# A change to a kernel

A Trainium2 kernel in raw Bass. Each change is traced through the code before it is run; then its result is given, and at the end why.

## The inputs

From the reference program:

~~~python
D_MODEL = 1024
BATCH = 1
SEQ = 1024
DEPTH = 2
N_META = 16
HEAD_DIM = 64
N_Q_HEADS = 16
N_KV_HEADS = 4
Q_PER_KV = N_Q_HEADS // N_KV_HEADS
D_ATTN = N_Q_HEADS * HEAD_DIM
D_KV = N_KV_HEADS * HEAD_DIM
WINDOW = 128
BLOCK = 128
ROPE_THETA = 10000.0
ATTN_SCALE = HEAD_DIM ** -0.5
NEG_INF = -1e30
D_SSM = D_MODEL // 2
SSM_GROUP = 16
N_SSM_GROUPS = D_SSM // SSM_GROUP
SSM_STATE = 64
DT_MIN = 1e-3
DT_MAX = 1e-1
D_FF = 4 * D_MODEL
RMS_EPS = 1e-6
D_IN = D_SSM + D_ATTN + 2 * D_KV + 2 * D_MODEL
kernel_name = "hybrid_s5_swa_sink_gated_block"
_drawn_inputs = setup_inputs
def setup_inputs(seed: int = 0) -> dict:
    key = jax.random.key(seed)
    ks = jax.random.split(key, 24)
    f32 = jnp.float32
    def nrm(k, shape, std):
        return std * jax.random.normal(k, shape, f32)
    G, N, C = N_SSM_GROUPS, SSM_STATE, SSM_GROUP
    a_im_init = math.pi * jnp.arange(N, dtype=f32)[None, None, :]
    return {
        "x": nrm(ks[0], (BATCH, SEQ, D_MODEL), 1.0),
        "meta_tokens": nrm(ks[1], (N_META, D_MODEL), 1.0),
        "norm_mix_pre": 1.0 + nrm(ks[2], (DEPTH, D_MODEL), 0.02),
        "norm_mix_post": 1.0 + nrm(ks[3], (DEPTH, D_MODEL), 0.02),
        "norm_mlp_pre": 1.0 + nrm(ks[4], (DEPTH, D_MODEL), 0.02),
        "norm_mlp_post": 1.0 + nrm(ks[5], (DEPTH, D_MODEL), 0.02),
        "w_in": nrm(ks[6], (DEPTH, D_MODEL, D_IN), D_MODEL ** -0.5),
        "ssm_a_re": -0.5 + nrm(ks[7], (DEPTH, G, N), 0.01),
        "ssm_a_im": a_im_init + nrm(ks[8], (DEPTH, G, N), 0.01),
        "ssm_log_dt": jax.random.uniform(ks[9], (DEPTH, G), f32, math.log(DT_MIN), math.log(DT_MAX)),
        "ssm_b_re": nrm(ks[10], (DEPTH, G, N, C), (2.0 * C) ** -0.5),
        "ssm_b_im": nrm(ks[11], (DEPTH, G, N, C), (2.0 * C) ** -0.5),
        "ssm_c_re": nrm(ks[12], (DEPTH, G, C, N), 0.5),
        "ssm_c_im": nrm(ks[13], (DEPTH, G, C, N), 0.5),
        "ssm_d": nrm(ks[14], (DEPTH, G, C), 1.0),
        "w_glu": nrm(ks[15], (DEPTH, D_SSM, D_SSM), D_SSM ** -0.5),
        "b_glu": nrm(ks[16], (DEPTH, D_SSM), 0.01),
        "attn_sinks": nrm(ks[17], (DEPTH, N_Q_HEADS), 0.5),
        "w_o_ssm": nrm(ks[18], (DEPTH, D_SSM, D_MODEL), D_SSM ** -0.5),
        "w_o_attn": nrm(ks[19], (DEPTH, D_ATTN, D_MODEL), D_ATTN ** -0.5),
        "w_out": nrm(ks[20], (DEPTH, D_MODEL, D_MODEL), D_MODEL ** -0.5),
        "w_up": nrm(ks[21], (DEPTH, D_MODEL, D_FF), D_MODEL ** -0.5),
        "w_down": nrm(ks[22], (DEPTH, D_FF, D_MODEL), D_FF ** -0.5),
    }
def setup_inputs(seed=0):
    import zlib
    import numpy as np
    out = dict(_drawn_inputs(seed))
    spreads = {}
    factors = {'norm_mix_post': 3.07,
     'norm_mlp_pre': 8.975,
     'norm_mlp_post': 9.74,
     'ssm_a_re': 64.0,
     'b_glu': 8.0,
     'attn_sinks': 8.0}
    for name, (base, spread) in spreads.items():
        noise = np.random.default_rng([zlib.crc32(name.encode()), seed]).standard_normal(out[name].shape)
        drawn = base * np.exp(spread * noise) if base else spread * noise
        out[name] = __import__('jax').numpy.asarray(drawn.astype(out[name].dtype))
    for name, factor in factors.items():
        out[name] = (out[name] * factor).astype(out[name].dtype)
    return out
~~~

## The kernel

This version passes the check below. Parts that the changes do not touch are left out, as marked.

~~~python
from contextlib import ExitStack
import numpy as np
import concourse.bass as bass
from concourse import mybir
P = 128
D = 1024
SEQ = 1024
NMETA = 16
DEPTH = 2
KD = D // P
L = SEQ + NMETA
NC3 = 3
CW = 348
LP = NC3 * CW
# ... lines 15 to 22 left out
CT = 8
NCH = L // CT
SEG, RUN = 13, 10
assert SEG * RUN == NCH and (SEG - 1) % 3 == 0 and (RUN - 1) % 3 == 0
NB = 4
DFF = 4 * D
EPS = 1e-6
# ... lines 30 to 33 left out
S_U, S_Q, S_K, S_V, S_G = 0, 4, 12, 14, 16
S_OA, S_GLU, S_OS, S_OUT, S_FF = 32, 40, 44, 52, 60
STRIPS = 124
A_PER, B_PER = 73, 55
A_INIT, B_INIT = 4, 4
# ... lines 39 to 43 left out
ds = bass.ds
# ... lines 45 to 52 left out
def b_use(s):
    if s < 16:
        return (s - 1) // 2
    if s < 60:
        return 8 + (s - 33) // 2
    return 23 + (s - 61) // 2
EVF, EVH = 16, 48
A_PRE1, A_POST1, B_PRE2, A_POST2 = 0, 39, 22, 72
def build(nc, x, meta, norms, w_in, a_re, a_im, log_dt, b_re, b_im, c_re, c_im, d_skip, w_glu, b_glu, sinks,
          w_o_ssm, w_o_attn, w_out, w_up, w_down, cos_t, sin_t, mask_t, mask0_t, ident_t, out):
    with ExitStack() as ctx:
# ... lines 64 to 66 left out
        TL = KD * LP
        HH, HL = at("h_hi", [P, KD, LP], 0, F32R), at("h_lo", [P, KD, LP], TL, F32R)
        XO = at("x_old", [P, KD, LP], TL)
        BH, BL = at("b_hi", [P, KD, LP], 2 * TL, F32R), at("b_lo", [P, KD, LP], 3 * TL, F32R)
        X, XR = at("x_res", [P, KD, LP], 4 * TL), at("z2_split", [P, KD, LP], 4 * TL, F32R)
# ... lines 72 to 83 left out
        MT = at("m_tiles", [P, 4, LP], M1)
# ... lines 85 to 99 left out
        QY = at("qy", [P, KD, LP], 2 * TL)
# ... lines 101 to 114 left out
        nv, ny, nt, rstd = (at(f"n_{k}", [P, LP], 2 * TL + i * LP) for i, k in enumerate(("v", "y", "t", "rstd")))
# ... lines 116 to 131 left out
        PA = ctx.enter_context(nc.psum_tensor("ps_a", [P, 3, 512], F32))
        PB = ctx.enter_context(nc.psum_tensor("ps_b", [P, 3, 512], F32))
# ... lines 134 to 140 left out
        xd = dram("x_spill", (KD, P, LP))
        gd = dram("gate_spill", (16, P, LP))
        ud = dram("u_spill", (512, CT, NCH))
        yd = dram("y_spill", (512, CT, NCH))
        def sem(name):
            return ctx.enter_context(nc.semaphore(name))
# ... lines 147 to 151 left out
        strip_done = sem("strip_done")
        free_a = sem("free_a")
        free_b = sem("free_b")
        init_tr = sem("init_tr")
        x_ready = sem("x_ready")
        sq_ready = sem("sq_ready")
# ... lines 158 to 163 stand in the diff
        h_ready = sem("h_ready")
        mix_sq = sem("mix_sq")
        mix_acc = sem("mix_acc")
        xo_loaded = sem("xo_loaded")
        post_scaled = sem("post_scaled")
        x_stored = sem("x_stored")
# ... lines 170 to 183 left out
        pt_act = sem("pt_act")
        pt_dve = sem("pt_dve")
        pv_done = sem("pv_done")
        y_out = sem("y_out")
        m0_done = [sem(f"meta_{k}") for k in ("scores", "max", "exp", "p", "tr", "pt", "pv", "y")]
        g_stored = sem("g_stored")
# ... lines 190 to 203 left out
        y_stored = sem("y_stored")
        yr_loaded = sem("yr_loaded")
        ys_hi = sem("ys_hi")
        ys_ready = sem("ys_ready")
# ... lines 208 to 213 left out
        ev_hi = sem("ev_hi")
        z2_ready = sem("z2_ready")
        mg_ready = sem("mg_ready")
        hid_ready = sem("hid_ready")
        relu_done = sem("relu_done")
        acc_done = sem("acc_done")
        passed = sem("passed")
# ... lines 221 to 234 left out
        def v3(t):
            return t.rearrange("p (c w) -> p c w", c=NC3)
        def pset(s):
            return PA if a_use(s) is not None else PB
        @block.sync
        def _(sp):
# ... lines 241 to 251 left out
            sp.dma_start(WRAW[:, 0, :, :], W["w_in"][0:D, 0:P].rearrange("(k p) c -> p k c", p=P)).then_inc(w_loaded[0], 16)
            with sp.Fori(0, DEPTH) as l:
                S = l * STRIPS
                def strip(s, par, rows, row0, col0, ks):
                    sp.wait_ge(w_split, s + 1)
                    sp.sem_inc(passed, 1)
# ... lines 258 to 284 left out
                sp.sem_inc(passed, 1)
                coef_loads(l * NB)
                def attention_loads(i, last=False):
# ... lines 288 to 290 left out
                    sp.wait_ge(y_stored, 128 * b + 128)
                    sp.sem_inc(passed, 1)
# ... lines 293 to 297 left out
                    sp.sem_inc(passed, 1)
# ... lines 299 to 314 left out
                def x_old(t, strips_done, j):
                    sp.wait_ge(strip_done, S + strips_done + 2)
                    sp.wait_ge(x_stored, 16 * ((1 + j) * KD + 16 * l))
                    sp.sem_inc(passed, 1)
# ... lines 319 to 339 left out
        def _(pe):
# ... lines 341 to 345 left out
            for k in range(KD):
                ps, fr = (PA, free_a) if k % 2 == 0 else (PB, free_b)
# ... lines 348 to 361 left out
            with pe.Fori(0, DEPTH) as l:
                S, A, B = l * STRIPS, l * A_PER + A_INIT, l * B_PER + B_INIT
# ... lines 364 to 369 left out
                def ksteps(ps, par, ks, rh, rl, k0, total, waits=None):
                    for k in ks:
                        if waits:
                            waits(k)
                        for t, (w, r) in enumerate(((WHI, rh), (WHI, rl), (WLO, rh))):
                            for c in range(NC3):
                                mm = pe.matmul(ps[:, c, 0:CW], w[:, par, k, :], r[:, k0 + k, c * CW:(c + 1) * CW],
                                               start=(k == 0 and t == 0), stop=(k == total - 1 and t == 2))
                    return mm
                def take(s_static, s, i2):
                    pe.wait_ge(w_split, S + s + 3)
                    if a_use(s_static) is not None:
                        pe.wait_ge(free_a, A + a_use(s_static) + i2 + 1)
                    else:
                        pe.wait_ge(free_b, B + b_use(s_static) + i2 + 1)
                def strips(s0, n, total, rh, rl, extra=0, waits=None):
                    with pe.Fori(0, n // 2) as i:
                        for par in range(2):
                            take(s0 + par, extra * 16 + s0 + 2 * i + par, i + extra * 8)
                            ksteps(pset(s0 + par), par, range(total), rh, rl, 0, total, waits).then_inc(strip_done, 1)
                strips(S_U, 14, KD, HH, HL, waits=lambda k: pe.wait_ge(h_ready, l * 16 + k + 1))
                for par in range(2):
                    take(S_V + par, S_V + par, 0)
                    ps = pset(S_V + par)
# ... lines 394 to 400 left out
                    mm.then_inc(strip_done, 1)
                pe.wait_ge(stage_qk, l * 9 + 1)
                pe.wait_ge(free_b, B + 8 + 1)
                pe.sem_inc(passed, 1)
# ... lines 405 to 410 left out
                pe.sem_inc(passed, 1)
# ... lines 412 to 417 left out
                pe.sem_inc(passed, 1)
# ... lines 419 to 434 left out
                def transposes(un, ev=None):
# ... lines 436 to 441 left out
                    pe.wait_ge(y_out, un + 1)
                    pe.transpose(PO[:, 256:384], pm_sb[:, :, :].rearrange("p a b -> p (a b)"), ident[:, :]).then_inc(tr_done, 1)
                def pv(un, kv):
                    pe.wait_ge(pt_act, un + 1)
                    pe.wait_ge(pt_dve, un + 1)
# ... lines 447 to 453 left out
                def banks_free(un):
                    pe.wait_ge(stt_done, 4 * un + 6)
                    pe.wait_ge(pt_act, un)
                    pe.wait_ge(pt_dve, un)
                    pe.sem_inc(passed, 1)
# ... lines 459 to 489 left out
                def s5_c(b):
                    pe.wait_ge(s5_scan, b + 1)
                    pe.wait_ge(toe_loaded, 128 * (b + 1))
                    pe.sem_inc(passed, 1)
# ... lines 494 to 502 left out
                pe.sem_inc(passed, 1)
                def attention(i, first=False):
                    b = l * NB + i
                    for u8 in range(8):
# ... lines 507 to 513 left out
                        if u8 % 2 == 0:
                            pe.wait_ge(w_split, S + S_G + gi + 4 * i + 3)
                            pe.wait_ge(free_a, A + 9 + gi + 4 * i + 1)
                            ksteps(PA, gi % 2, range(0, 4), HH, HL, 0, KD)
                        else:
                            ksteps(PA, gi % 2, range(4, 8), HH, HL, 0, KD).then_inc(strip_done, 1)
                        if u8 == 0:
                            s5_a0(b, un)
                        elif u8 == 1 and not first:
# ... lines 523 to 525 left out
                            s5_a(b, un)
                        elif u8 == 4:
                            s5_b(b, un)
                        if not (first and u8 == 0):
                            pv(un - 1, (kv - 1) % NKV)
                        transposes(un, ev.get(u8) if u8 else None)
                attention(0, first=True)
# ... lines 533 to 543 stand in the diff
                strips(S_OUT, 8, KD, BH, BL, waits=lambda k: pe.wait_ge(mg_ready, l * KD + k + 1))
                post_stats(A_POST1, 8)
                take(S_FF, S_FF, 0)
                pe.wait_ge(free_b, B + B_PRE2 + 1)
                for k in range(KD):
                    pe.wait_ge(h_ready, l * 16 + 8 + k + 1)
                    mm = ksteps(PA, 0, [k], HH, HL, 0, KD)
                    if k == KD - 1:
                        mm.then_inc(strip_done, 1)
                    pe.wait_ge(sq_ready, l * 16 + 8 + k + 1)
                    for c in range(NC3):
                        mm = pe.matmul(PB[:, c, 0:CW], ones[:, :], sqr[:, k % 2, c * CW:(c + 1) * CW],
                                       start=(k == 0), stop=(k == KD - 1))
                    mm.then_inc(sq_used, 1)
                def quarter(q, first=False):
                    if first:
                        take(S_FF + 1, S_FF + 1, 0)
                        ksteps(PB, 1, range(KD), HH, HL, 0, KD).then_inc(strip_done, 1)
                        strips(S_FF + 2, 6, KD, HH, HL)
                    else:
                        strips(S_FF, 8, KD, HH, HL, extra=q)
                    strips(S_FF + 8, 8, KD, BH, BL, extra=q,
                           waits=lambda k: pe.wait_ge(hid_ready, l * 32 + q * 8 + k + 2))
# ... lines 567 to 570 left out
                pe.wait_ge(free_a, A + A_PER + 1)
                pre_stats(l * 16 + 16)
            A, B = DEPTH * A_PER + A_INIT, DEPTH * B_PER + B_INIT
            pe.wait_ge(x_ready, 16 * DEPTH + 1)
            for n in range(NBLK):
                ps, fr, u0 = (PA, free_a, A) if n % 2 == 0 else (PB, free_b, B)
# ... lines 577 to 582 left out
        def _(act):
            for k in range(2):
                act.sem_inc(u_stored[k], 16)
            act.sem_inc(g_stored, 16)
            def w_high(s, par):
                s2 = s[1]
                act.wait_ge(w_loaded[par], 16 * (s2 + 1))
                act.wait_ge(strip_done, s[0] + 1)
                act.activation(WHI[:, par, :, :], WRAW[:, par, :, :], ACT.Copy).then_inc(w_hi, 1)
            w_high((0, 0), 0)
            act.wait_ge(const_loaded, 16 * 14)
            act.activation(bgluh[:, :, :], bglu[:, :, :], ACT.Copy, scale=0.5)
            act.wait_ge(pool_init, 1)
            for k in range(KD):
                ps, fr = (PA, free_a) if k % 2 == 0 else (PB, free_b)
                act.wait_ge(init_tr, k + 1)
                act.activation(X[:, k, NMETA:L].rearrange("p (c w) -> p c w", c=2), ps[:, 0:2, :], ACT.Copy)
                act.activation(X[:, k, 0:NMETA], ps[:, 2, 0:NMETA], ACT.Copy).then_inc(fr, 1)
                act.wait_ge(fr, k // 2 + 2)
                act.drain()
                act.dma_start(xd[k], X[:, k, :]).then_inc(x_stored, 16)
            def square(k, q0):
                act.wait_ge(sq_used, q0 + k + 1)
                act.activation(sqr[:, k % 2, :], X[:, k, :], ACT.Square).then_inc(sq_ready, 1)
            for k in range(KD):
                square(k, 0)
            with act.Fori(0, DEPTH) as l:
                S, S2 = l * STRIPS, l * (STRIPS // 2)
                A, B = l * A_PER + A_INIT, l * B_PER + B_INIT
                def nxt(s, i):
# ... lines 613 to 624 stand in the diff
                with act.Fori(0, 2) as i:
                    for par in range(2):
                        nxt(S_U + par, i)
                        act.wait_ge(strip_done, S + S_U + par + 2 * i + 3)
                        act.activation(v3(ut[:, :]), pset(par)[:, :, 0:CW], ACT.Copy).then_inc(freed(par), 1)
                        act.drain()
                        act.wait_ge(u_stored[par], 16 * (2 * l + i) + 16)
                        act.activation(ust[:, par, :, :], ut[:, 0:L].rearrange("p (j t) -> p t j", t=CT),
                                       ACT.Copy).then_inc(u_copied, 1)
# ... lines 634 to 639 left out
                act.activation(T2p[:, 16:32], T1p[:, 112:128], ACT.Sin, scale=-1.0, bias=float(np.pi / 2)).then_inc(s5_e[1], 1)
                with act.Fori(0, 5) as i:
                    for par in range(2):
                        nxt(S_Q + par, i)
                        act.wait_ge(strip_done, S + S_Q + par + 2 * i + 3)
                        act.wait_ge(rope_done, l * 10 + 2 * i + par + 1)
                        for qd in range(4):
                            o, r = 32 * qd, 32 * (qd ^ 1)
                            act.activation(v3(rot[o:o + 32, :]), pset(par)[r:r + 32, :, 0:CW], ACT.Copy).then_inc(rot_ready, 1)
                act.wait_ge(pool_init, l * 5 + 6)
                for par in range(2):
                    nxt(S_V + par, 0)
                    act.wait_ge(strip_done, S + S_V + par + 3)
                    ps = pset(par)
# ... lines 654 to 657 left out
                    mm.then_inc(freed(par), 1)
# ... lines 659 to 676 left out
                act.activation(pt_sb[0:NMETA, 0, 0:2, :], PT[0][0:NMETA, 0:256].rearrange("p (a b) -> p a b", a=2),
                               ACT.Copy).then_inc(m0_done[5], 1)
                act.wait_ge(m0_done[6], l + 1)
                def s5_outputs(i):
# ... lines 681 to 688 left out
                    for t in range(CT):
                        act.dma_start(yd[ds(i * P, P), t, :].rearrange("(g c) j -> c g j", g=8),
                                      Uch[CG * t:CG * t + CG, :, :]).then_inc(y_stored, 16)
                def attention(i, first=False, last=False):
                    b = l * NB + i
                    for u8 in range(8):
# ... lines 695 to 707 left out
                        else:
                            act.wait_ge(strip_done, S + S_G + gi + 4 * i + 3)
                            act.wait_ge(g_stored, 16 * (l * 16 + 4 * i + gi) + 16)
                            act.activation(v3(gst[:, :]), PA[:, :, 0:CW], ACT.Tanh, scale=0.5).then_inc(free_a, 1)
                            act.wait_ge(free_a, A + 9 + gi + 4 * i + 2)
                            act.dma_start(gd[ds(4 * i + gi, 1), :, :].rearrange("o p w -> p (o w)"), gst[:, :]).then_inc(g_stored, 16)
                        if u8 == 0:
                            act.wait_ge(s5_pe, 3 * b + 1)
                            for ri in range(2):
                                for g2 in range(2):
                                    src = PS[0][NS * g2:NS * g2 + NS, ri * P:(ri + 1) * P].rearrange(
                                        "q (p g c) -> q p g c", p=4, g=2)[:, :, g2, :]
                                    mm = act.activation(Cc[NS * g2:NS * g2 + NS, :, ri, :], src, ACT.Copy,
                                                        scale=1.0 - 2.0 * ri)
# ... lines 722 to 724 left out
                        elif u8 == 3:
                            act.wait_ge(s5_pe, 3 * b + 2)
                            for hf in range(2):
                                act.activation(Gs[0:CG, hf::2, :],
                                               PT[hf][0:CG, :].rearrange("p (a b) -> p a b", a=4), ACT.Copy)
                            act.activation(Min[:, :, :, :].rearrange("q p r w -> q (p r w)").rearrange("q (c w) -> q c w", c=2),
                                           PB[:, 0:2, :], ACT.Copy).then_inc(s5_ev, 1)
                        elif u8 == 4:
                            act.wait_ge(s5_pe, 3 * b + 3)
                            for p in (2, 3, 0, 1):
                                mm = act.activation(St[:, p, :, 1:NCH + 1], BK4[p][:, 0:2 * NCH].rearrange(
                                    "p (a b) -> p a b", a=2), ACT.Copy)
                            mm.then_inc(s5_ev, 1)
                        if kv == 0:
                            act.wait_ge(pv_done, un + 1)
                            act.activation(vst[:, :, :], Vb[:, ds(2 * i + u8 // 4, 2), :], ACT.Copy)
                        act.wait_ge(tr_done, un + 2)
                        act.activation(pt_sb[:, 0, :, :], PT[0].rearrange("p (a b) -> p a b", a=4), ACT.Copy)
                        for g in range(4):
                            mm = act.activation(ptm_sb[32 * g:32 * g + 32, g, :], PO[32 * g:32 * g + 32, 256:384], ACT.Copy)
                        mm.then_inc(pt_act, 1)
                stage(0)
                attention(0, first=True)
# ... lines 748 to 762 stand in the diff
                    act.wait_ge(ge[2], l * 4 + i + 1)
# ... lines 764 to 769 stand in the diff
                        act.wait_ge(strip_done, S + S_GLU + par + 2 * i + 3)
                        act.activation(v3(MT[:, 2, :]), pset(par)[:, :, 0:CW], ACT.Tanh, scale=0.5,
                                       bias=bgluh[:, ds(l, 1), ds(2 * i + par, 1)].rearrange("p a b -> p (a b)")
                                       ).then_inc(freed(par), 1)
                        act.wait_ge(ev_f, l * EVF + 4 + 2 * i + par + 1)
                        act.activation(XR[:, ds(2 * i + par, 1), :], MT[:, 3:4, :], ACT.Copy, scale=0.25).then_inc(ev_hi, 1)
                with act.Fori(0, 4) as i:
                    for par in range(2):
                        nxt(S_OS + par, i)
                        act.wait_ge(ev_f, l * EVF + 8 + 2 * i + par + 1)
                        act.activation(BH[:, ds(2 * i + par, 1), :], MT[:, 3:4, :], ACT.Copy, scale=0.5).then_inc(ev_hi, 1)
                act.wait_ge(mg_ready, l * KD + KD)
                act.sem_inc(passed, 1)
                with act.Fori(0, 4) as i:
                    for par in range(2):
                        nxt(S_OUT + par, i)
                        act.wait_ge(strip_done, S + S_OUT + par + 2 * i + 3)
                        act.wait_ge(mix_acc, l * 16 + 2 * i + par + 1)
# ... lines 788 to 810 stand in the diff
                            if last:
                                t = 2 * i + par
                                if par == 0:
                                    act.wait_ge(free_a, A + a_use(S_FF + 8) + 8 * q + i + 2)
                                else:
# ... lines 816 to 825 stand in the diff
                    act.dma_start(xd[k], X[:, k, :]).then_inc(x_stored, 16)
            for n in range(NBLK):
                act.wait_ge(out_tr, n + 1)
                if n >= 2:
                    act.wait_ge(out_stored[n % 2], 16 * (n // 2))
                ps, fr, u0 = (PA, free_a, DEPTH * A_PER + A_INIT) if n % 2 == 0 else (PB, free_b, DEPTH * B_PER + B_INIT)
                act.activation(OT[:, n % 2, :].rearrange("p (c w) -> p c w", c=2), ps[:, 0:2, :], ACT.Copy).then_inc(fr, 1)
# ... lines 833 to 837 left out
            act.wait_ge(g_stored, 16 * (16 * DEPTH) + 16)
            act.wait_ge(y_stored, 128 * NB * DEPTH + 128)
# ... lines 840 to 842 left out
        def _(dve):
            dve.sem_inc(w_split, 2)
            dve.sem_inc(free_a, 1)
            dve.sem_inc(free_b, 1)
            dve.sem_inc(rope_done, 1)
            dve.sem_inc(stt_done, 2)
            dve.sem_inc(y_out, 1)
            dve.sem_inc(hid_ready, 1)
            dve.sem_inc(pv_done, 1)
            def w_low(s, par):
                dve.wait_ge(w_hi, s + 1)
                dve.tensor_tensor(WLO[:, par, :, :], WRAW[:, par, :, :], WHI[:, par, :, :].bitcast(F32),
                                  ALU.subtract).then_inc(w_split, 1)
            def split_low(lo, src, hi, scale, done):
                dve.scalar_tensor_tensor(out=lo, in0=src, scalar=scale, in1=hi.bitcast(F32), op0=ALU.mult,
                                         op1=ALU.subtract).then_inc(done, 1)
            w_low(0, 0)
            dve.wait_ge(const_loaded, 16 * 14)
            with dve.Fori(0, DEPTH) as l:
                S = l * STRIPS
                A, B = l * A_PER + A_INIT, l * B_PER + B_INIT
# ... lines 864 to 869 stand in the diff
                    dve.drain()
                    dve.tensor_tensor(nt[:, :], nt[:, :], ny[:, :], ALU.mult)
                    dve.drain()
                    dve.scalar_tensor_tensor(out=rstd, in0=nt[:, :], scalar=1.5, in1=ny[:, :], op0=ALU.add, op1=ALU.mult)
                    dve.drain()
# ... lines 875 to 881 stand in the diff
                        if k < KD:
                            dve.scalar_tensor_tensor(out=X[:, k, :], in0=X[:, k, :], scalar=gain(gi, k), in1=rstd[:, :],
                                                     op0=ALU.mult, op1=ALU.mult).then_inc(post_scaled, 1)
                        if pre is not None and k >= lag:
# ... lines 886 to 892 stand in the diff
                        dve.drain()
                    if k < KD:
                        dve.scalar_tensor_tensor(out=nx[:, k % 2, :], in0=X[:, k, :], scalar=gain(0, k), in1=rstd[:, :],
                                                 op0=ALU.mult, op1=ALU.mult).then_inc(hx_ready, 1)
                    if k > 0:
                        dve.wait_ge(hx_hi, l * 16 + k)
                        split_low(HL[:, k - 1, :], nx[:, (k - 1) % 2, :], HH[:, k - 1, :], 1.0, h_ready)
                with dve.Fori(0, 2) as i:
                    for par in range(2):
                        w_low(S + S_U + par + 1 + 2 * i, (par + 1) % 2)
                dve.wait_ge(tab_loaded, 64 * (l + 1))
                dve.sem_inc(passed, 1)
                def rope(par, i, s0, tile, dst):
                    w_low(S + s0 + par + 1 + 2 * i, (par + 1) % 2)
                    dve.drain()
                    dve.wait_ge(rot_ready, 4 * (l * 10 + tile + 1))
                    dve.tensor_tensor(v3(rt1[:, :]), pset(par)[:, :, 0:CW], v3(cosb[:, :]), ALU.mult).then_inc(freed(par), 1)
# ... lines 910 to 946 left out
                dve.tensor_copy(QY[:, :, 0:NMETA], PO[:, 0:P].rearrange("p (t q) -> p t q", t=KD)).then_inc(m0_done[7], 1)
                def y_store(un, kv, n):
                    dve.wait_ge(pv_done, un + 2)
                    dve.tensor_copy(QY[:, 2 * kv:2 * kv + 2, ds(NMETA + n * P, P)],
                                    PO[:, 0:256].rearrange("p (a b) -> p a b", a=2)).then_inc(y_out, 1)
                def attention(i, first=False):
                    for u8 in range(8):
# ... lines 954 to 984 left out
                        if not (first and u8 == 0):
                            y_store(un - 1, (kv - 1) % NKV, 2 * i + (u8 - 1) // NKV)
                        dve.wait_ge(tr_done, un + 2)
                        dve.tensor_copy(pt_sb[:, 1, :, :], PT[1].rearrange("p (a b) -> p a b", a=4)).then_inc(pt_dve, 1)
                attention(0, first=True)
                with dve.Fori(1, NB) as i:
                    attention(i)
                y_store(l * 32 + 31, NKV - 1, NBLK - 1)
# ... lines 993 to 1000 stand in the diff
                        dve.wait_ge(strip_done, S + S_OA + t + 3)
                        dve.wait_ge(gate_loaded[par], 16 * (l * 8 + i + 1))
# ... lines 1003 to 1009 stand in the diff
                    dve.wait_ge(ge[0], l * 4 + i + 1)
                    dve.tensor_scalar(MT[:, 2, 0:L], MT[:, 2, 0:L], 0.044715, 1.0, ALU.mult, ALU.add)
                    dve.drain()
                    dve.tensor_tensor(tk(MT[:, 2, 0:L]), tk(MT[:, 2, 0:L]), yr, ALU.mult).then_inc(ge[2], 1)
                    dve.wait_ge(ge[3], l * 4 + i + 1)
                    dve.scalar_tensor_tensor(out=xz, in0=tk(MT[:, 3, 0:L]), scalar=1.0, in1=yr,
# ... lines 1016 to 1021 stand in the diff
                        w_low(S + S_GLU + par + 1 + 2 * i, (par + 1) % 2)
                        dve.drain()
                        if par == 0:
                            dve.wait_ge(free_a, A + a_use(S_GLU) + i + 2)
                        else:
                            dve.wait_ge(free_b, B + b_use(S_GLU + 1) + i + 2)
                        dve.scalar_tensor_tensor(out=MT[:, 3:4, :], in0=MT[:, 2:3, :], scalar=1.0, in1=X[:, ds(4 + k, 1), :],
                                                 op0=ALU.add, op1=ALU.mult).then_inc(ev_f, 1)
                        dve.wait_ge(ev_hi, l * EVH + 4 + k + 1)
                        split_low(XR[:, ds(4 + k, 1), :], MT[:, 3:4, :], XR[:, ds(k, 1), :], 0.25, z2_ready)
                with dve.Fori(0, 4) as i:
                    for par in range(2):
                        t = 2 * i + par
                        w_low(S + S_OS + par + 1 + 2 * i, (par + 1) % 2)
                        dve.wait_ge(strip_done, S + S_OS + t + 3)
                        dve.wait_ge(gate_loaded[par], 16 * (l * 8 + 4 + i + 1))
                        dve.scalar_tensor_tensor(out=v3(MT[:, 2, :]), in0=v3(MT[:, par, :]), scalar=1.0,
                                                 in1=pset(par)[:, :, 0:CW], op0=ALU.add, op1=ALU.mult).then_inc(freed(par), 1)
                        dve.drain()
                        dve.tensor_tensor(MT[:, 3:4, :], MT[:, 2:3, :], QY[:, ds(t, 1), :], ALU.add).then_inc(ev_f, 1)
                        dve.wait_ge(ev_hi, l * EVH + 8 + t + 1)
                        split_low(BL[:, ds(t, 1), :], MT[:, 3:4, :], BH[:, ds(t, 1), :], 0.5, mg_ready)
# ... lines 1044 to 1064 stand in the diff
                        for par in range(2):
                            t = 2 * i + par
                            w_low(S + S_FF + 8 + par + 1 + 2 * i + 16 * q, (par + 1) % 2)
# ... lines 1068 to 1073 stand in the diff
            def await_(s, v):
                pool.wait_ge(s, v)
                pool.sem_inc(passed, 1)
            pool.sem_inc(mix_acc, 1)
            pool.sem_inc(x_ready, 1)
            pool.sem_inc(y_stored, 128)
            pool.memset(ones[:, :], 1.0)
            pool.memset(X[:, :, L:LP], 0.0)
            pool.drain()
            pool.sem_inc(pool_init, 1)
# ... lines 1084 to 1090 left out
            with pool.Fori(0, DEPTH) as l:
                await_(h_ready, l * 16 + 8)
                await_(x_stored, 16 * (KD + 16 * l))
# ... lines 1094 to 1105 left out
                await_(s5_coef, 64 * (l + 1))
# ... lines 1107 to 1127 left out
                pool.sem_inc(s5_e[0], 1)
                await_(s5_e[1], l + 1)
# ... lines 1130 to 1191 left out
                await_(rope_done, l * 10 + 11)
                for k in range(2):
                    await_(u_stored[k], 16 * (2 * l + 2) + 16)
# ... lines 1195 to 1203 left out
                def input_matrices(i):
                    b, pr = l * NB + i, ds(4 * i, 4)
                    await_(b_loaded, 112 * (b + 1))
# ... lines 1207 to 1213 left out
                    pool.sem_inc(s5_min, 1)
                def batch(i):
                    b, pr = l * NB + i, ds(4 * i, 4)
                    await_(s5_ev, 3 * b + 1)
                    if not isinstance(i, int) or i > 0:
                        await_(s5_out, b)
# ... lines 1220 to 1223 left out
                    pool.sem_inc(s5_w, 1)
                    await_(s5_ev, 3 * b + 2)
# ... lines 1226 to 1231 left out
                    await_(s5_ev, 3 * b + 3)
# ... lines 1233 to 1254 left out
                        for k in range(3):
                            step(at_r(ds(3 * r3 + k, 1), 1, SEG), at_r(ds(RUN - 1, 1), 0, SEG - 1), ds(3 * r3 + k + 1, 1), SEG - 1)
                    pool.sem_inc(s5_scan, 1)
                input_matrices(0)
                with pool.Fori(0, NB - 1) as i:
                    batch(i)
                    await_(toe_loaded, 128 * (l * NB + i + 1))
                    input_matrices(i + 1)
                batch(NB - 1)
                await_(y_stored, 128 * NB * (l + 1) + 128)
                await_(y_out, l * 32 + 33)
                for k in range(4):
                    pool.dma_start(X[:, k, 0:L], yd[k * P:(k + 1) * P, :, :].rearrange("c t j -> c (t j)")).then_inc(yr_loaded, 16)
                await_(g_stored, 16 * 16 * (l + 1) + 16)
                def gate(t, par):
                    pool.dma_start(MT[:, par:par + 1, :], gd[ds(t, 1), :, :].rearrange("o p w -> p o w")).then_inc(gate_loaded[par], 16)
                A, B = l * A_PER + A_INIT, l * B_PER + B_INIT
                for par in range(2):
                    gate(8 + par, par)
                with pool.Fori(1, 4) as i:
                    for par in range(2):
                        await_(free_a if par == 0 else free_b,
                                     (A + a_use(S_OA) if par == 0 else B + b_use(S_OA + 1)) + i + 1)
                        gate(8 + 2 * i + par, par)
                for par in range(2):
                    await_(free_a if par == 0 else free_b,
                                 (A + a_use(S_OA) if par == 0 else B + b_use(S_OA + 1)) + 4 + 1)
                    gate(par, par)
                with pool.Fori(1, 4) as i:
                    for par in range(2):
                        await_(free_a if par == 0 else free_b,
                                     (A + a_use(S_OS) if par == 0 else B + b_use(S_OS + 1)) + i + 1)
                        gate(2 * i + par, par)
                await_(mg_ready, l * KD + KD)
                for j in range(2):
                    if j == 1:
                        await_(h_ready, l * 16 + 16)
                        await_(sq_ready, l * 16 + 16)
                        await_(x_stored, 16 * (2 * KD + 16 * l))
                        pool.memset(X[:, :, :], 0.0).then_inc(acc_done, 1)
                        await_(relu_done, l * 32 + 32)
                    pool.memset(MT[:, 0, :], 0.0)
                    pool.drain()
                    with pool.Fori(0, KD) as t:
                        await_(mix_sq, l * 16 + 8 * j + t + 1)
                        tt(MT[:, 0, :], MT[:, 0, :], MT[:, 1, :], ALU.add).then_inc(mix_acc, 1)
                        pool.drain()
                    for k in range(KD):
                        await_(xo_loaded, 16 * (l * 16 + j * 8 + k + 1))
                        await_(post_scaled, l * 16 + j * 8 + k + 1)
                        tt(X[:, k, :], X[:, k, :], XO[:, k, :], ALU.add).then_inc(x_ready, 1)
# ... lines 1306 to 1308 left out
def shape_constants():
# ... lines 1310 to 1312 left out
    cos[:, :L] = np.tile(np.cos(ang), (4, 1))
# ... lines 1314 to 1341 left out
~~~

## The check

Each version is built for the chip and then run in the instruction-level simulator with its race detector on. The run must end, and the outputs must be finite and agree with the reference within bounds. A version can fail by a data race, a semaphore race, a deadlock, NaN or inf, wrong values, a read of memory that it has not written, or a refusal by the build. The simulator fills memory that was never written with NaN and refuses most reads of bytes that still belong to an earlier tile.

## Change 1, to the kernel above

~~~diff
--- before.py
+++ after.py
@@ -158,6 +158,7 @@
         sq_used = sem("sq_used")
         stat_done = sem("stat_done")
         var_done = sem("var_done")
+        ln_done = sem("ln_done")
         rs0_done = sem("rs0_done")
         hx_ready = sem("hx_ready")
         hx_hi = sem("hx_hi")
@@ -533,11 +534,17 @@
                 with pe.Fori(1, NB) as i:
                     attention(i)
                 pv(l * 32 + 31, NKV - 1)
+                strips(S_OA, 2, KD, HH, HL, waits=lambda k: pe.wait_ge(ys_ready, l * KD + k + 1))
+                pe.wait_ge(free_b, B + b_use(S_OA + 1) + 2)
+                pe.wait_ge(pt_act, l * 32 + 32)
+                pe.wait_ge(pt_dve, l * 32 + 32)
                 s5_c(l * NB + NB - 1)
+                take(S_OA + 2, S_OA + 2, 0)
+                ksteps(PA, 0, range(KD), HH, HL, 0, KD).then_inc(strip_done, 1)
                 pe.wait_ge(s5_out_ev, NB * (l + 1))
-                pe.wait_ge(y_out, l * 32 + 33)
-                pe.sem_inc(passed, 1)
-                strips(S_OA, 8, KD, HH, HL, waits=lambda k: pe.wait_ge(ys_ready, l * KD + k + 1))
+                take(S_OA + 3, S_OA + 3, 0)
+                ksteps(PB, 1, range(KD), HH, HL, 0, KD).then_inc(strip_done, 1)
+                strips(S_OA + 4, 4, KD, HH, HL)
                 zl = BL[:, 4:8, :]
                 strips(S_GLU, 4, 4, BL, zl, waits=lambda k: pe.wait_ge(z_ready, l * 4 + k + 1))
                 strips(S_OS, 8, 4, XR, XR[:, 4:8, :], waits=lambda k: pe.wait_ge(z2_ready, l * 4 + k + 1))
@@ -613,12 +620,12 @@
                     w_high((S + s + 1 + 2 * i, S2 + (s + 1) // 2 + i), (s + 1) % 2)
                 def freed(s):
                     return free_a if a_use(s) is not None else free_b
-                def rsqrt0(freed, n):
-                    act.wait_ge(freed, n + 2)
-                    act.activation(ny[:, :], nv[:, :], ACT.Ln)
+                def rsqrt0(sums, n, ps):
+                    act.wait_ge(sums, n)
+                    act.activation(v3(ny[:, :]), ps[:, :, 0:CW], ACT.Ln, scale=1.0 / D, bias=EPS).then_inc(ln_done, 1)
                     act.drain()
                     act.activation(ny[:, :], ny[:, :], ACT.Exp, scale=-0.5).then_inc(rs0_done, 1)
-                rsqrt0(free_a, A + A_PRE1)
+                rsqrt0(sq_used, l * 16 + KD + 2, PA)
                 for k in range(KD):
                     act.wait_ge(hx_ready, l * 8 + k + 1)
                     act.activation(HH[:, k, :], nx[:, k % 2, :], ACT.Copy).then_inc(hx_hi, 1)
@@ -748,15 +755,14 @@
                 with act.Fori(1, NB - 1) as i:
                     attention(i)
                 attention(NB - 1, last=True)
+                act.wait_ge(strip_done, S + 31 + 3)
+                for k in range(KD):
+                    act.wait_ge(y_out, l * 32 + 30 + k // 2)
+                    act.activation(HH[:, k, :], QY[:, k, :], ACT.Copy).then_inc(ys_hi, 1)
+                for par in range(2):
+                    nxt(S_OA + par, 0)
                 s5_outputs(NB - 1)
-                act.wait_ge(strip_done, S + 31 + 3)
-                act.wait_ge(y_out, l * 32 + 33)
-                act.sem_inc(passed, 1)
-                with act.Fori(0, KD) as k:
-                    act.activation(HH[:, ds(k, 1), :], QY[:, ds(k, 1), :], ACT.Copy).then_inc(ys_hi, 1)
-                with act.Fori(0, 4) as i:
-                    for par in range(2):
-                        nxt(S_OA + par, i)
+                def gelu(i):
                     act.wait_ge(yr_loaded, 64 * (l + 1))
                     act.activation(MT[:, 2, 0:L].rearrange("p (j t) -> p j t", t=CT),
                                    X[:, ds(i, 1), 0:L].rearrange("p o (t j) -> p (o j) t", t=CT), ACT.Square).then_inc(ge[0], 1)
@@ -764,6 +770,11 @@
                     act.activation(MT[:, 3, 0:L], MT[:, 2, 0:L], ACT.Tanh, scale=0.7978845608028654).then_inc(ge[3], 1)
                     act.wait_ge(ev_f, l * EVF + i + 1)
                     act.activation(BL[:, ds(i, 1), :], X[:, ds(4 + i, 1), :], ACT.Copy, scale=0.5).then_inc(ev_hi, 1)
+                with act.Fori(1, 4) as i:
+                    for par in range(2):
+                        nxt(S_OA + par, i)
+                    gelu(i - 1)
+                gelu(3)
                 with act.Fori(0, 2) as i:
                     for par in range(2):
                         nxt(S_GLU + par, i)
@@ -788,23 +799,30 @@
                         act.activation(v3(MT[:, 1, :]), pset(par)[:, :, 0:CW], ACT.Square).then_inc(mix_sq, 1)
                         act.activation(X[:, ds(2 * i + par, 1), :].rearrange("p o (c w) -> p (o c) w", c=NC3),
                                        pset(par)[:, :, 0:CW], ACT.Copy).then_inc(freed(par), 1)
-                rsqrt0(free_a, A + A_POST1)
+                nxt(S_FF, 0)
+                rsqrt0(stat_done, l * 2 + 1, PA)
                 for k in range(KD):
                     act.wait_ge(x_ready, l * 16 + k + 2)
                     act.activation(HH[:, k, :], X[:, k, :], ACT.Identity,
                                    scale=gains[:, ds(l, 1), 2, k:k + 1].rearrange("p a b -> p (a b)")).then_inc(hx_hi, 1)
                     square(k, l * 16 + 8)
                     act.dma_start(xd[k], X[:, k, :]).then_inc(x_stored, 16)
-                rsqrt0(free_b, B + B_PRE2)
-                def mlp(q, last):
-                    with act.Fori(0, 4) as i:
+                rsqrt0(sq_used, l * 16 + 8 + KD + 2, PB)
+                def up_strip(q, par, i):
+                    act.wait_ge(relu_done, l * 32 + q * 8 + 2 * i + par + 1)
+                    act.wait_ge(hid_ready, l * 32 + q * 8 + 2 * i + par + 1)
+                    act.activation(MT[:, 3, :], MT[:, 2, :], ACT.Square)
+                    act.drain()
+                    act.activation(BH[:, ds(2 * i + par, 1), :], MT[:, 3:4, :], ACT.Copy).then_inc(ev_hi, 1)
+                def mlp(q, first=False, last=False):
+                    if first:
+                        up_strip(0, 0, 0)
+                        nxt(S_FF + 1, 0)
+                        up_strip(0, 1, 0)
+                    with act.Fori(int(first), 4) as i:
                         for par in range(2):
                             nxt(S_FF + par, i + 8 * q)
-                            act.wait_ge(relu_done, l * 32 + q * 8 + 2 * i + par + 1)
-                            act.wait_ge(hid_ready, l * 32 + q * 8 + 2 * i + par + 1)
-                            act.activation(MT[:, 3, :], MT[:, 2, :], ACT.Square)
-                            act.drain()
-                            act.activation(BH[:, ds(2 * i + par, 1), :], MT[:, 3:4, :], ACT.Copy).then_inc(ev_hi, 1)
+                            up_strip(q, par, i)
                     with act.Fori(0, 4) as i:
                         for par in range(2):
                             nxt(S_FF + 8 + par, i + 8 * q)
@@ -816,10 +834,11 @@
                                     act.wait_ge(free_b, B + b_use(S_FF + 9) + 8 * q + i + 2)
                                 act.wait_ge(mix_acc, l * 16 + 8 + t + 1)
                                 act.activation(MT[:, 1:2, :], X[:, ds(t, 1), :], ACT.Square).then_inc(mix_sq, 1)
-                with act.Fori(0, 3) as q:
-                    mlp(q, False)
-                mlp(3, True)
-                rsqrt0(free_a, A + A_POST2)
+                mlp(0, first=True)
+                with act.Fori(1, 3) as q:
+                    mlp(q)
+                mlp(3, last=True)
+                rsqrt0(stat_done, l * 2 + 2, PA)
                 for k in range(KD):
                     act.wait_ge(x_ready, l * 16 + 8 + k + 2)
                     square(k, l * 16 + 16)
@@ -864,6 +883,7 @@
                 def freed(s):
                     return free_a if a_use(s) is not None else free_b
                 def rsqrt(ps, freed, r, rstd):
+                    dve.wait_ge(ln_done, l * 4 + r + 1)
                     dve.tensor_scalar(v3(nv[:, :]), ps[:, :, 0:CW], 1.0 / D, EPS, ALU.mult, ALU.add).then_inc(freed, 1)
                     dve.wait_ge(rs0_done, l * 4 + r + 1)
                     dve.scalar_tensor_tensor(out=nt[:, :], in0=nv[:, :], scalar=-0.5, in1=ny[:, :], op0=ALU.mult, op1=ALU.mult)
@@ -875,7 +895,6 @@
                 def gain(i, k):
                     return gains[:, ds(l, 1), i, k:k + 1].rearrange("p a b -> p (a b)")
                 def post_norm(j, gi, r, pre=None):
-                    dve.wait_ge(stat_done, l * 2 + j + 1)
                     rsqrt(PA, free_a, r, rstd[:, :])
                     lag = 3
                     for k in range(KD + (lag if pre is not None else 0)):
@@ -886,7 +905,6 @@
                             t = k - lag
                             dve.wait_ge(hx_hi, l * 16 + 8 + t + 1)
                             split_low(HL[:, t, :], X[:, t, :], HH[:, t, :], gain(pre, t), h_ready)
-                dve.wait_ge(sq_used, l * 16 + KD + 2)
                 rsqrt(PA, free_a, 0, rstd[:, :])
                 for k in range(KD + 1):
                     if k > 1:
@@ -993,8 +1011,7 @@
                 with dve.Fori(0, KD) as k:
                     dve.wait_ge(ys_hi, l * KD + k + 1)
                     split_low(HL[:, ds(k, 1), :], QY[:, ds(k, 1), :], HH[:, ds(k, 1), :], 1.0, ys_ready)
-                dve.memset(X[:, 4:8, L:LP], 0.0)
-                with dve.Fori(0, 4) as i:
+                def m1(i):
                     for par in range(2):
                         w_low(S + S_OA + par + 1 + 2 * i, (par + 1) % 2)
                         t = 2 * i + par
@@ -1003,7 +1020,7 @@
                         dve.scalar_tensor_tensor(out=QY[:, ds(t, 1), :].rearrange("p o (c w) -> p (o c) w", c=NC3),
                                                  in0=v3(MT[:, par, :]), scalar=1.0, in1=pset(par)[:, :, 0:CW],
                                                  op0=ALU.add, op1=ALU.mult).then_inc(freed(par), 1)
-                    dve.wait_ge(yr_loaded, 64 * (l + 1))
+                def gelu(i):
                     yr = X[:, ds(i, 1), 0:L].rearrange("p o (t j) -> p (o j) t", t=CT)
                     xz = X[:, ds(4 + i, 1), 0:L].rearrange("p o (j t) -> p (o j) t", t=CT)
                     tk = lambda t: t.rearrange("p (j t) -> p j t", t=CT)
@@ -1016,6 +1033,12 @@
                                              op0=ALU.add, op1=ALU.mult).then_inc(ev_f, 1)
                     dve.wait_ge(ev_hi, l * EVH + i + 1)
                     split_low(BL[:, ds(4 + i, 1), :], X[:, ds(4 + i, 1), :], BL[:, ds(i, 1), :], 0.5, z_ready)
+                m1(0)
+                dve.memset(X[:, 4:8, L:LP], 0.0)
+                with dve.Fori(1, 4) as i:
+                    m1(i)
+                    gelu(i - 1)
+                gelu(3)
                 with dve.Fori(0, 2) as i:
                     for par in range(2):
                         k = 2 * i + par
@@ -1044,21 +1067,27 @@
                 with dve.Fori(0, 4) as i:
                     for par in range(2):
                         w_low(S + S_OUT + par + 1 + 2 * i, (par + 1) % 2)
+                w_low(S + S_FF + 1, 1)
                 post_norm(0, 1, 1, pre=2)
-                dve.wait_ge(sq_used, l * 16 + 8 + KD + 2)
                 rsqrt(PB, free_b, 2, MT[:, 0, :])
-                with dve.Fori(0, 4) as q:
-                    with dve.Fori(0, 4) as i:
+                def up_strip(q, par, i):
+                    t = 2 * i + par
+                    dve.wait_ge(strip_done, S + S_FF + t + 16 * q + 3)
+                    dve.scalar_tensor_tensor(out=v3(MT[:, 2, :]), in0=pset(par)[:, :, 0:CW], scalar=0.0,
+                                             in1=v3(MT[:, 0, :]), op0=ALU.max, op1=ALU.mult).then_inc(relu_done, 1)
+                    dve.drain()
+                    dve.sem_inc(freed(par), 1)
+                    dve.wait_ge(ev_hi, l * EVH + 16 + q * 8 + t + 1)
+                    split_low(BL[:, ds(t, 1), :], MT[:, 3:4, :], BH[:, ds(t, 1), :], 1.0, hid_ready)
+                def mlp(q, first=False):
+                    if first:
+                        up_strip(0, 0, 0)
+                        w_low(S + S_FF + 2, 0)
+                        up_strip(0, 1, 0)
+                    with dve.Fori(int(first), 4) as i:
                         for par in range(2):
-                            t = 2 * i + par
                             w_low(S + S_FF + par + 1 + 2 * i + 16 * q, (par + 1) % 2)
-                            dve.wait_ge(strip_done, S + S_FF + t + 16 * q + 3)
-                            dve.scalar_tensor_tensor(out=v3(MT[:, 2, :]), in0=pset(par)[:, :, 0:CW], scalar=0.0,
-                                                     in1=v3(MT[:, 0, :]), op0=ALU.max, op1=ALU.mult).then_inc(relu_done, 1)
-                            dve.drain()
-                            dve.sem_inc(freed(par), 1)
-                            dve.wait_ge(ev_hi, l * EVH + 16 + q * 8 + t + 1)
-                            split_low(BL[:, ds(t, 1), :], MT[:, 3:4, :], BH[:, ds(t, 1), :], 1.0, hid_ready)
+                            up_strip(q, par, i)
                     dve.wait_ge(acc_done, l + 1)
                     dve.sem_inc(passed, 1)
                     with dve.Fori(0, 4) as i:
@@ -1068,6 +1097,9 @@
                             dve.wait_ge(strip_done, S + S_FF + 8 + t + 16 * q + 3)
                             xt = X[:, ds(t, 1), :].rearrange("p o (c w) -> p (o c) w", c=NC3)
                             dve.tensor_tensor(xt, xt, pset(par)[:, :, 0:CW], ALU.add).then_inc(freed(par), 1)
+                mlp(0, first=True)
+                with dve.Fori(1, 4) as q:
+                    mlp(q)
                 post_norm(1, 3, 3)
         @block.gpsimd
         def _(pool):
~~~

### Trace

1. Hunks in order.
 - Semaphore: adds `ln_done`.
 - PE after attention: two `S_OA` strips move ahead of the last `s5_c`. New waits on `free_b`, `pt_act` and `pt_dve` stand before it, strips `S_OA+2` and `S_OA+3` are placed around `s5_out_ev`, and the `y_out` wait goes.
 - ACT `rsqrt0`: Ln reads PSUM directly (PA or PB), writes `ny`, increments `ln_done`; its wait becomes `sq_used` or `stat_done`.
 - ACT after attention: the `HH` copies and `nxt(S_OA+par, 0)` move ahead of `s5_outputs(NB - 1)`; gelu is shifted one trip behind.
 - ACT post-norm and MLP: `nxt(S_FF, 0)` is hoisted, `mlp(0)` is peeled, `up_strip` is factored out.
 - DVE: `rsqrt` waits `ln_done`; the `stat_done` and `sq_used` waits go; `m1`/`gelu` are split; `w_low(S + S_FF + 1, 1)` is hoisted; `mlp(0)` is peeled.
 - Pool: no hunk changes it.

2. `ln_done`. ACT calls `rsqrt0` four times per layer, and DVE waits `l * 4 + r + 1` for r = 0..3: 1, 2, 3, 4, then 5 to 8. The counts agree. DVE reads the same PSUM banks as the Ln only after this wait, so the two engines do not meet in a bank. PE reuses the banks only after DVE's `then_inc(freed, 1)`, which follows both reads.

3. Sum waits. Squares wait `q0+k+1` on `sq_used`, which fits a start of 2. Eight sums give 10 = `l * 16 + KD + 2` at l = 0; PRE2 gives 18 = `8 + KD + 2`; layer 1 gives 26. `stat_done` at `l*2+1` and `l*2+2` repeats the values of the removed `j + 1` waits. These agree.

4. Does the early write of `ny` (offset `2 * TL + LP`, the bytes of `BH[:, 1, :]`) strike a live reader? At r = 1 the sums follow PE's `S_OUT` strips, and the Trainium skill says matmuls complete in program order, so `BH` has been read. At r = 2 and at the next layer's r = 0, ACT has already waited `x_ready` for all k. That needs `post_scaled`, which DVE raises after its last `ny` read. At r = 3 the `stat_done` wait follows the last down strips. Closed. The Ln takes PSUM input and an SBUF output, legal for ScalarE, and the skill allows immediate scale and bias. How the builder holds the `EPS` immediate is not printed.

5. FFN peel. `nxt(S_FF, 0)` converts strip 61 into slot 1: it waits `w_loaded[1]` at 16 × (S2+31) and `strip_done` at S+62, meaning strip 59, the slot's last user, is done. DVE's `w_low(S + S_FF + 1, 1)` waits `w_hi` at S+62. PE's `take(61)` needs `w_split` S+64, which that gives. Next, `nxt(S_FF + 1, 0)` makes strip 62 after `up_strip(0, 0, 0)` on both engines. The loop then runs i = 1..3, giving strips 63 to 68. No strip is skipped or repeated. q then runs 1, 2, 3 on both engines. Closed.

6. First two `S_OA` strips on PE. Strip 32 waits `ys_ready` `l*KD+k+1` up to 8 at l = 0. DVE raises that in `split_low`, after `ys_hi`; ACT waits `y_out` at `30 + k // 2`, and for k = 7 this is 33, the value of the removed PE wait. So the last `PO` read precedes strip 33 on PB. `pv(31)` had waited `pt_act` and `pt_dve` at 32. The removed wait is covered through this chain.

7. Weights for those strips. ACT's `nxt(32, 0)` waits `strip_done` S+34 (strip 31 done) and `nxt(33, 0)` waits S+35 (strip 32 done). Both now stand before `s5_outputs(NB - 1)`, and DVE's `w_low` in `m1(0)` follows them. Neither waits on the last `s5_c`, so strips 32 and 33 can be multiplied.

8. What must happen before the moved `s5_c`? PE executes `pe.wait_ge(free_b, B + b_use(S_OA + 1) + 2)`. At l = 0, B = 4 and `b_use(33)` = 8 + 0 = 8, so the wait is for 14. `take(33)` itself waited for 4 + 8 + 0 + 1 = 13. The fourteenth count is the release of strip 33. That is `.then_inc(freed(par), 1)` in DVE's `m1(0)` with par = 1. Resolved against the passing code: strip 35 has `b_use` 9 and would wait 4 + 9 + 1 = 14, the same release.

9. What does `m1(0)` wait for? For par 0 and then par 1: `dve.wait_ge(gate_loaded[par], 16 * (l * 8 + i + 1))`, which is 16 at i = 0, l = 0. Is 16 available beforehand? The printed increments are in `gate(t, par)` only, 16 each. Per layer each par gets four `S_OA` gates and four `S_OS` gates, eight, which matches the `l * 8` in the wait, so there is no spare count. The first comes from `gate(8 + par, par)` on Pool.

10. When does Pool issue `gate(8 + par, par)`? Its program order is `batch(NB - 1)`, then `await_(y_stored, 128 * NB * (l + 1) + 128)`, then `await_(y_out, ...)`, four loads of `yd`, `await_(g_stored, ...)`, and only then the gates. At l = 0 the first wait is for 128 × 4 + 128 = 640.

11. Who supplies 640? Pool starts `y_stored` at 128. Each `s5_outputs` issues CT = 8 DMAs of 16, so 128. Batches 0, 1 and 2 bring it to 512. The last 128 must come from ACT's `s5_outputs(NB - 1)`. The head of that function, lines 681 to 688, is left out. Its role is shown by PE's `pe.wait_ge(s5_out_ev, NB * (l + 1))` after `s5_c` and by its stores of `Uch` to `yd`: it evacuates what `s5_c` of that batch puts in PSUM. That needs the `s5_c(l * NB + NB - 1)` of step 8.

12. The ring closes. PE is held at `free_b` 14 before `s5_c(3)`. DVE is held in `m1(0)` at `gate_loaded[0]` 16 before it can release strip 33. Pool is held at `y_stored` 640 before it issues a gate. ACT is held in `s5_outputs(3)` for the `s5_c` that PE has not issued. In the earlier order `s5_c` came before any `S_OA` strip, so `y_stored` could reach 640 without a release from DVE; moving the strips ahead turned that into a cycle. Could `free_b` reach 14 another way? The first use of PB after the count reached 13 that is released through `free_b` is strip 33, and every other printed increment comes earlier or belongs to a later use. No timing helps.

13. Remaining places. `gelu` in trip i works on i − 1 after `m1(i)`; both DVE and ACT run `gelu` 0 to 3, with `ge` and `ev_f` counts unchanged. DVE lost its own `yr_loaded` wait, but waits `ge[0]`, which ACT raises after `yr_loaded`. The `X[:, 4:8, L:LP]` memset moves behind `m1(0)`, still before its readers.

14. Weighing: the cycle of step 12 is met in the first layer on every schedule and precedes all later risk. The one unprinted part is the head of `s5_outputs`; if it did not wait for the last `s5_c`, the result would be a race instead, yet the passing kernel needs that wait. The forecast is a hang.

Verdict before the run: it deadlocks (chance of passing: 4 in 100).

### Result

The version failed with a data race.

~~~text
RaceCondition: Single-core race (core 0)
READ(n_v_98) without proper synchronization with prior op WRITE(n_v_98) which is DVE instruction #2, but this READ is only synchronized with DVE instructions through #0.
Prior Instruction I-7720 : DVE TensorScalarPtr wait:S[ln_done]>=R[DVE_tmp_7717] out=[dt.float32@n_v_98_set:[[1044, 128], [1, 1044]]] in=[dt.float32@ps_a_set:[[1536, 128], [512, 3], [1, 348]], 0.0009765625, 0.000001] op0=AluOpType.mult reverse0=False op1=AluOpType.add reverse1=False apply_transpose=False is_tensor_scalar_addr=False is_scalar_tensor_tensor=False is_tensor_tensor_scan=False negate_second_output=False  update:S[free_a]++1
Current Instruction I-7722 : DVE TensorScalarPtr wait:S[rs0_done]>=R[DVE_tmp_7717] out=[dt.float32@n_t_100_set:[[1044, 128], [1, 1044]]] in=[dt.float32@n_v_98_set:[[1044, 128], [1, 1044]], -0.5, dt.float32@n_y_99_set:[[1044, 128], [1, 1044]]] op0=AluOpType.mult reverse0=False op1=AluOpType.mult reverse1=False apply_transpose=False is_tensor_scalar_addr=False is_scalar_tensor_tensor=True is_tensor_tensor_scan=False negate_second_output=False 
~~~

## Trying a fix

DVE instruction #2, the `tensor_scalar` into `nv`, raises `free_a`; I-7722 reads `nv` after waiting only `rs0_done`, with DVE synchronized through #0. Formerly ACT's Ln read `nv` after `free_a`, so `rs0_done` proved that write complete. Changing Ln to read `ps` cut this chain; queue order is no completion. The shared `rsqrt` needs a drain before that read, which mends all four calls and keeps the direct Ln.

Step 12's ring waits behind it: strip 33 is released only after `gate_loaded[0]`, which needs `y_stored` 640 and hence the last `s5_c`. In this patch its `free_b` wait goes. Gate strips share PA with S5 work, so strip 32 can stay ahead; strip 33 on PB must follow `s5_out_ev`.

~~~diff
--- before.py
+++ after.py
@@ -535,15 +535,14 @@
                     attention(i)
                 pv(l * 32 + 31, NKV - 1)
-                strips(S_OA, 2, KD, HH, HL, waits=lambda k: pe.wait_ge(ys_ready, l * KD + k + 1))
-                pe.wait_ge(free_b, B + b_use(S_OA + 1) + 2)
+                take(S_OA, S_OA, 0)
+                ksteps(PA, 0, range(KD), HH, HL, 0, KD,
+                       lambda k: pe.wait_ge(ys_ready, l * KD + k + 1)).then_inc(strip_done, 1)
                 pe.wait_ge(pt_act, l * 32 + 32)
                 pe.wait_ge(pt_dve, l * 32 + 32)
                 s5_c(l * NB + NB - 1)
-                take(S_OA + 2, S_OA + 2, 0)
-                ksteps(PA, 0, range(KD), HH, HL, 0, KD).then_inc(strip_done, 1)
                 pe.wait_ge(s5_out_ev, NB * (l + 1))
-                take(S_OA + 3, S_OA + 3, 0)
+                take(S_OA + 1, S_OA + 1, 0)
                 ksteps(PB, 1, range(KD), HH, HL, 0, KD).then_inc(strip_done, 1)
-                strips(S_OA + 4, 4, KD, HH, HL)
+                strips(S_OA + 2, 6, KD, HH, HL)
                 zl = BL[:, 4:8, :]
                 strips(S_GLU, 4, 4, BL, zl, waits=lambda k: pe.wait_ge(z_ready, l * 4 + k + 1))
@@ -886,4 +885,5 @@
                     dve.wait_ge(ln_done, l * 4 + r + 1)
                     dve.tensor_scalar(v3(nv[:, :]), ps[:, :, 0:CW], 1.0 / D, EPS, ALU.mult, ALU.add).then_inc(freed, 1)
+                    dve.drain()
                     dve.wait_ge(rs0_done, l * 4 + r + 1)
                     dve.scalar_tensor_tensor(out=nt[:, :], in0=nv[:, :], scalar=-0.5, in1=ny[:, :], op0=ALU.mult, op1=ALU.mult)
~~~

The drain completes `nv` before its read. Strip 32 needs no gate, and ACT's `nxt(S_OA + 1, 0)` needs only strip 32, so `s5_c`, the stores and the gates can follow. Strip 33 then finds PB evacuated, and six strips complete the eight with unchanged counts. The remaining risk lies in left-out load waits on SP, which now meet earlier weight conversions, and in the left-out bank use of the last S5 batch. Both likely hold. Chance of passing: 80 in 100.

The patched version passed the check.

The run confirms the drain in `rsqrt` and the strip order together, not each alone (not run on a chip). The patch cures the race and gives up strip 33's place ahead of `s5_c` and strip 34's place ahead of the `s5_out_ev` wait. That strip "must follow `s5_out_ev`" only while Pool awaits `y_stored` before its first gates; whether the gates could be loaded into `MT` earlier rests on left-out lines. `nxt(S_OA + 1, 0)` also waits `w_loaded[0]`. The ring and the bank use rest on left-out lines. No printed line shows that gate strips "share PA with S5 work": strip 32 can stay ahead only if the last `s5_c` leaves its result in PA alone, since that result is read only after a gate has been loaded.

## Why change 1 failed

The rule, from the Trainium skill's VectorE page: queue order does not make a same-engine read after a write safe. Before the change `act.wait_ge(freed, n + 2)` in `rsqrt0` protected the pair. By the skill's PSUM page, a drain waits until the engine is idle. Chip harm is unclear: the skill measured stale `[P,1]` statistics and stale tails, whereas here both instructions stream the same 1044 columns in order.

The trace in hindsight. No step visited `nv`. Step 4 closed the early `ny` write, but never asked what the removed `act.wait_ge(freed, n + 2)` had ordered for `nv`. The printed `rsqrt` shows the write and the read with only an `rs0_done` wait between them, while later pairs carry `dve.drain()`.

Step 14 is false in treating the cycle as the first fault: `rsqrt` with r = 0 runs before any attention, so the race is met earlier.

The recounts of steps 8 to 11 hold: 13 and 14 on `free_b`, 640 on `y_stored`, 16 on `gate_loaded`. The cycle of step 12 follows if, as the trace infers, the left-out head of `s5_outputs` waits for `s5_c`; no run reached it. The patched version lacks it: the `free_b` wait is gone and only strip 32 precedes the last `s5_c`, so neither a gate nor a release by DVE's `m1(0)` stands before that batch.

To carry over. When a change drops a cross-engine wait, list every buffer the old round trip ordered, including a same-engine write and read on the engine that gave the removed increment, and find what orders each pair now.
